# A change to a kernel

A Trainium2 kernel in Tile. Each change is traced through the code before it is run; then its result is given, and at the end why.

## The inputs

From the reference program:

~~~python
D_MODEL = 1024
BATCH = 1
SEQ = 256
DEPTH = 1
GRID_W = 64
NA_HEADS = 8
NA_HEAD_DIM = 64
NA_WIN_ROWS_MAX = 8
NA_WIN_COLS = 16
NA_WIDTH = NA_HEADS * NA_HEAD_DIM
MLA_HEADS = 8
MLA_Q_RANK = 256
MLA_KV_RANK = 128
MLA_NOPE_DIM = 64
MLA_ROPE_DIM = 32
MLA_V_DIM = 64
MLA_QK_DIM = MLA_NOPE_DIM + MLA_ROPE_DIM
MLA_WIDTH = MLA_HEADS * MLA_V_DIM
ROPE_THETA = 10000.0
ATTN_BLOCK = 128
IN_SPLITS = (NA_WIDTH, NA_WIDTH, NA_WIDTH, MLA_Q_RANK, MLA_KV_RANK, MLA_ROPE_DIM, D_MODEL, D_MODEL)
IN_COLS = 3 * NA_WIDTH + MLA_Q_RANK + MLA_KV_RANK + MLA_ROPE_DIM + 2 * D_MODEL
N_EXPERTS = 64
TOP_K = 8
N_GROUPS = 8
TOPK_GROUPS = 4
EXPERT_FF = 256
SHARED_FF = 256
ROUTED_SCALE = 2.5
MOE_CHUNK = 128
EPS = 1e-6
NEG_BIG = -1e30
DEPTH_2 = 2
CTX_LEN = 256
CHUNK = 128
A_HEADS = 4
A_HEAD_DIM = 128
A_W = A_HEADS * A_HEAD_DIM
B_GROUPS = 4
B_GROUP_DIM = 128
B_W = B_GROUPS * B_GROUP_DIM
AB_IN = 3 * A_W + 2 * B_W
AB_OUT = A_W + B_W
C_HEADS = 16
C_KV_HEADS = 4
C_HEAD_DIM = 64
def setup_inputs(seed=0):
    out = dict(first_inputs(seed))
    for name, value in second_inputs(seed + 1).items():
        if name != "x":
            out[name + "_2"] = value
    return out
def setup_inputs(seed=0):
    import zlib
    import numpy as np
    out = dict(_drawn_inputs(seed))
    spreads = {}
    factors = {'g_norm1': 8.0,
     'g_na_q': 8.0,
     'g_na_k': 8.0,
     'na_rpb': 8.0,
     'g_q_lat': 8.0,
     'w_uq': 3.748,
     'g_kv_lat': 8.0,
     'g_mla_q': 8.0,
     'g_mla_k': 8.0,
     'ctx_2': 4.189,
     'norm_g_2': 7.477,
     'ada_b_2': 3.0,
     'v_norm_g_2': 8.0,
     'spatial_b_2': 8.0,
     'sink_logit_2': 8.0,
     'final_g_2': 2.884}
    for name, (base, spread) in spreads.items():
        noise = np.random.default_rng([zlib.crc32(name.encode()), seed]).standard_normal(out[name].shape)
        drawn = base * np.exp(spread * noise) if base else spread * noise
        out[name] = __import__('jax').numpy.asarray(drawn.astype(out[name].dtype))
    for name, factor in factors.items():
        out[name] = (out[name] * factor).astype(out[name].dtype)
    return out
~~~

## The kernel

This version passes the check below. Parts that the changes do not touch are left out, as marked.

~~~python
import math
from contextlib import ExitStack
import numpy as np
import concourse.bass as bass
import concourse.tile as tile
from concourse import mybir
from concourse._compat import with_exitstack
F = mybir.dt.float32
R = mybir.dt.float32r
I32 = mybir.dt.int32
BF = mybir.dt.bfloat16
AF = mybir.ActivationFunctionType
# ... lines 13 to 21 left out
def kernel_body(ctx: ExitStack, tc: tile.TileContext, A, out, dbg=None):
# ... lines 23 to 26 left out
        if dbg is not None and name in dbg:
# ... lines 28 to 31 left out
    hlp = ctx.enter_context(tc.tile_pool(name="hlp", bufs=3))
    psum = ctx.enter_context(tc.tile_pool(name="psum", bufs=6, space=PSUM))
    psbg = ctx.enter_context(tc.tile_pool(name="psbg", bufs=2, space=PSUM))
# ... lines 35 to 65 left out
    def rsqrt(o, ss, n, mean):
# ... lines 67 to 72 left out
        for _ in range(3):
# ... lines 74 to 76 left out
    def rsqrt1(ss, mean):
# ... lines 78 to 82 left out
        for _ in range(3):
# ... lines 84 to 93 left out
        t = pool.tile([128, 2, 1024], R, name="hl", tag="hl")[:, :, :k * n].rearrange("p h (k n) -> p h k n", n=n)
# ... lines 95 to 100 left out
    class Dense:
        def __init__(self, pool, bufs=3, ahead=2):
            self.pool, self.bufs, self.ahead, self.live = pool, bufs, ahead, 0
            self.todo, self.ready = [], []
        def nat(self, act, w3, c0, w, evac, plan=None):
# ... lines 106 to 113 left out
            def run(parts):
                if "ps" not in job:
                    job["ps"] = [bank([128, 512], "ps_d") for _ in range(2)]
                done = []
                for q, t in parts:
# ... lines 119 to 123 left out
                    if q == nk // 2 - 1:
                        done.append(t)
# ... lines 126 to 128 left out
                for t in done:
# ... lines 130 to 132 left out
            for parts in plan:
                new = [q for q, _ in parts if q not in seen]
                seen.update(new)
                q = new[0] if new else None
                self.todo.append((q is not None and (lambda q=q: prep(q)), lambda parts=parts: run(parts)))
        def tr(self, act, w3, c0, evac):
# ... lines 139 to 143 left out
            def run(cb):
                if cb == 0:
                    job["ps"] = bank([128, 2, 256], "ps_dt")
                hl = job.pop(cb)
# ... lines 148 to 152 left out
            for cb in range(2):
                self.todo.append((lambda cb=cb: prep(cb), lambda cb=cb: run(cb)))
        def fill(self, n):
            while self.todo and len(self.ready) < n:
# ... lines 157 to 162 left out
                self.todo.pop(0)
                self.ready.append(run)
        def step(self, n=1):
            for _ in range(n):
# ... lines 167 to 169 left out
                run = self.ready.pop(0)
                self.fill(self.ahead)
                run()
        def flush(self):
            while self.todo or self.ready:
# ... lines 175 to 186 left out
    def transpose_rows(xn):
        r = []
        for k2 in range(4):
            ps = bank([128, 2, 256], "ps_t")
            for kk in range(2):
                k = 2 * k2 + kk
                for t in range(2):
                    T.transpose(ps[:, kk, 128 * t:128 * t + 128], xn[:, t, 128 * k:128 * k + 128], ident)
            r.append(ps)
        return r
    def affine_hl(pss, a, b, hl, pool):
        for k2 in range(4):
            f = pool() if callable(pool) else pool.tile([128, 2, 256], F, name="hfull", bufs=2)
            for kk in range(2):
                k = 2 * k2 + kk
                S.activation(f[:, kk], pss[k2][:, kk], AF.Identity, scale=a[:, k:k + 1], bias=b[:, k:k + 1])
            hi, lo = hl[0][:, 2 * k2:2 * k2 + 2], hl[1][:, 2 * k2:2 * k2 + 2]
# ... lines 204 to 209 left out
    def turn_tile(xn, t, a, b, hl, tmp, pk=False):
# ... lines 211 to 330 left out
    class Ada:
        def __init__(self):
            self.q = []
            self.gen = None
            for names, which in ((("shift1", "scale1"), 0), (("gate1", "shift2"), 0), (("scale2", "gate2"), 0),
                                 (("shift_0", "scale_0"), 1), (("gate_0", "gate_1"), 1), (("shift_1", "scale_1"), 1)):
                self.q.append(ada_group(names, which))
        def step(self, n=1):
            for _ in range(n):
                while self.q:
# ... lines 341 to 343 left out
                    except StopIteration:
                        self.q.pop(0)
        def until(self, name):
            while name not in cols:
# ... lines 348 to 422 left out
            t1 = wk.tile([128, 256], F, name="t1")
            V.tensor_tensor(t1, pf[g], gbT[:, g], OP.mult)
            split(yT[0][:, 4 + g], yT[1][:, 4 + g], t1)
        four_a(0)
        step(1)
        four_a(1)
        four_b(0)
        step(1)
        four_c(0)
        four_a(2)
        four_b(1)
        step(1)
        four_c(1)
        four_a(3)
        four_b(2)
        step(1)
        four_c(2)
        four_b(3)
        four_c(3)
        for h in range(4):
            ps = bank([128, 256], "ps_sv")
            for n in range(2):
                mm(ps[:, 128 * n:128 * n + 128], v[:, n, 128 * h:128 * h + 128], swt[:, h], True, True)
            V.scalar_tensor_tensor(sv[:, h].rearrange("p (n q) -> p n q", n=2), ps.rearrange("p (n q) -> p n q", n=2),
                                   vg[:, h:h + 1], sb[:, h].unsqueeze(1).to_broadcast([128, 2, 128]), op0=OP.mult, op1=OP.add)
            step(1)
        side()
        step(4)
        step(8)
    def residual(wk, x, gate, then=None):
        def f(t, c0, w, ps):
            tmp = wk.tile([128, 512], F, name="tmp")
            V.tensor_tensor(tmp, ps, gate[:, c0:c0 + w], OP.mult)
            (V if then and c0 else G).tensor_tensor(x[:, t, c0:c0 + w], x[:, t, c0:c0 + w], tmp, OP.add)
            if then and c0:
                then(t)
        return f
    f1 = ExitStack()
    fp = f1.enter_context(tc.tile_pool(name="fp", bufs=1))
    hT = hl_tiles(fp, 8, "hT")
    D = Dense(hlp)
    with ExitStack() as st:
        n0 = st.enter_context(tc.tile_pool(name="n0c", bufs=1))
        xn = n0.tile([128, 2, 1024], F, name="xn")
        for t in range(2):
            norm_tile(X[:, t], xn[:, t])
        ada.step(6)
        pss = transpose_rows(xn)
        ada.until("scale1")
        affine_hl(pss, cols["scale1"][:, 0], cols["shift1"][:, 0], hT, n0)
    class Stream:
        def __init__(self):
            self.items, self.dense, self.cut = [], [], 0
        def nat(self, act, w3, c0, w, evac):
            nk, job = w3.shape[1], {}
            def run(u, hl):
                if u == 0:
                    job["ps"] = [bank([128, 512], "ps_b", psbg) for _ in range(2)]
                for t in range(2):
                    for k in range(2):
                        mm3(job["ps"][t][:, :w], [a[:, 2 * u + k, 128 * t:128 * t + 128] for a in act],
                            (hl[0][:, k], hl[1][:, k]), u == 0 and k == 0, 2 * u + k == nk - 1)
                if 2 * u + 2 == nk:
                    for t in range(2):
                        evac(t, c0, w, job["ps"][t][:, :w])
            for u in range(nk // 2):
                self.add(w3[:, 4 * (u // 2):4 * (u // 2) + 4, c0:c0 + w], (4, w), slice(2 * (u % 2), 2 * (u % 2) + 2),
                         lambda hl, u=u: run(u, hl))
        def tr(self, act, w3, c0, evac):
            job = {}
            def run(u, hl):
                if u == 0:
                    job["ps"] = [bank([128, 256], "ps_bt", psbg) for _ in range(2)]
                for c in range(2):
                    for k in range(4):
                        mm3(job["ps"][c], [x[:, k, 128 * c:128 * c + 128] for x in hl], [a[:, 4 * u + k] for a in act],
                            u == 0 and k == 0, u == 1 and k == 3)
                if u == 1:
                    for c in range(2):
                        evac(c0 // 128 + c, job["ps"][c])
# ... lines 503 to 512 stand in the diff
                if self.cut % 2 == 0:
                    self.raw = load(view, dims)
                self.dense[self.cut] = (hl_unit(hlp, self.raw[:, rows]), run)
                self.cut += 1
        def step(self, n=1):
# ... lines 518 to 524 stand in the diff
                self.split(i + 1 + i % 2)
                hl, run = self.dense[i]
                self.dense[i] = None
                run(hl)
                self.split(i + 2 + i % 2)
        def flush(self):
            while self.items:
                self.step()
    def shared_items(B, pool):
        raw, ps = [], []
        sa_ = pool.tile([128, 512], F, name="f2").rearrange("p (a b) -> p a b", b=256)
        def up(i, c):
            if c == 0:
                raw.append(load(pk(A[("w_sh_gate", "w_sh_up")[i]][0]), (8, 256)))
                ps.append(bank([128, 2, 256], "ps_bt", psbg))
            for k in range(8):
                mm(ps[i][:, c], raw[i][:, k, 128 * c:128 * c + 128], hf[:, k], k == 0, k == 7)
            if c:
                if i == 0:
                    S.activation(sa_, ps[0], AF.Silu)
                else:
                    V.tensor_tensor(sa_, sa_, ps[1], OP.mult)
        def dn(n, t):
            if n == 0 and t == 0:
                raw.append(load(kp(A["w_sh_down"][0]), (2, 1024)))
            p = bank([128, 512], "ps_b", psbg)
            for j in range(2):
# ... lines 552 to 561 stand in the diff
        w_ab, w_o = kp(A["w_in_ab_2"][0]), kp(A["w_out_ab_2"][0])
        h = hl_tiles(late, 8, "hc")
        kc = late.tile([128, 2, 256], F, name="kc")
        y = mp2.tile([128, 8, 256], F, name="hf")
        cx = y.rearrange("p a b -> p (a b)").rearrange("p (t d) -> p t d", t=2)
        g = pool.tile([128, 4, 256], F, name="gc")
        st = {}
        def ctx_in():
            nc.gpsimd.dma_start(cx, A["ctx_2"][0].rearrange("(t p) d -> p t d", p=128))
        def half(name):
            if name is None or name not in st:
                st[name] = pool.tile([128, 2, 512], F, name="m4")
            return st[name]
        def norm(l):
            def stats():
                norm_rows(cx, cx, half(None).rearrange("p a b -> p (a b)"))
            def turn(k2):
                a, b = cols[f"scale_{l}"][:, 1], cols[f"shift_{l}"][:, 1]
                ps = bank([128, 2, 256], "ps_bt", psbg)
                f = pool.tile([128, 512], F, name="f2").rearrange("p (a b) -> p a b", b=256)
                for kk in range(2):
                    k = 2 * k2 + kk
                    for t in range(2):
                        T.transpose(ps[:, kk, 128 * t:128 * t + 128], cx[:, t, 128 * k:128 * k + 128], ident)
                    S.activation(f[:, kk], ps[:, kk], AF.Identity, scale=a[:, k:k + 1], bias=b[:, k:k + 1])
# ... lines 587 to 593 stand in the diff
            S.copy(half("xb")[:, t], ps)
        def ev_g(c, ps):
            S.activation(g[:, c % 4], ps, AF.Silu)
        def four_in():
            st["fc"] = pool.tile([128, 1280], F, name="c5")
            nc.gpsimd.dma_start(st["fc"], A["cfour"])
        def four(i):
            fc = st["fc"]
            if i > 0:
                pf = bank([128, 256], "ps_f2", psbg)
                mm(pf, fc[:, 1024:1152], st["af"][:, 0:256], True, False)
                mm(pf, fc[:, 1152:1280], st["af"][:, 256:512], False, True)
                V.tensor_tensor(y[:, 3 + i], pf, g[:, i - 1], OP.mult)
            if i < 4:
                ps = bank([128, 512], "ps_f", psbg)
                for t in range(2):
                    mm(ps, half("xb")[:, t, 128 * i:128 * i + 128], fc[:, 512 * t:512 * t + 512], t == 0, t == 1)
                st["af"] = pool.tile([128, 512], F, name="f2")
                S.copy(st["af"], ps)
        B.call(four_in)
        B.nat(h, w_ab, 1536, 512, ev_xb)
# ... lines 615 to 621 stand in the diff
            S.activation(half("v")[:, t], ps, AF.Identity, accum_out=st["sum"][:, 0, t:t + 1])
        def space_in():
            c5 = pool.tile([128, 1280], F, name="c5")
            st["sw"] = c5[:, :512].rearrange("p (h q) -> p h q", q=128)
            st["sb"] = c5[:, 512:1024].rearrange("p (h q) -> p h q", q=128)
            st["vg"] = c5[:, 1024:1028]
            nc.gpsimd.dma_start(st["sw"], A["spw"])
            nc.gpsimd.dma_start(st["sb"], A["spatial_b_2"].to_broadcast([128, 4, 128]))
            nc.gpsimd.dma_start(st["vg"], A["v_norm_g_2"].rearrange("o (h c) -> c (o h)", c=128))
        def ln():
            v, s2 = half("v"), st["sum"]
            V.tensor_scalar(s2[:, 0], s2[:, 0], 1.0 / 512, None, op0=OP.mult)
            for t in range(2):
                V.tensor_scalar(v[:, t], v[:, t], s2[:, 0, t:t + 1], None, op0=OP.subtract)
                S.activation(pool.tile([128, 512], F, name="f2"), v[:, t], AF.Square, accum_out=s2[:, 1, t:t + 1])
            r = small.tile([128, 2], F, name="rv")
            rsqrt(r, s2[:, 1], 2, 1.0 / 512)
            for t in range(2):
                V.tensor_scalar(v[:, t], v[:, t], r[:, t:t + 1], None, op0=OP.mult)
        def space():
            for h2 in range(2):
                ps = bank([128, 2, 256], "ps_sv", psbg)
                for hh in range(2):
                    i = 2 * h2 + hh
                    for n in range(2):
                        mm(ps[:, hh, 128 * n:128 * n + 128], half("v")[:, n, 128 * i:128 * i + 128], st["sw"][:, i], True, True)
                    V.scalar_tensor_tensor(y[:, i].rearrange("p (n q) -> p n q", n=2), ps[:, hh].rearrange("p (n q) -> p n q", n=2),
                                           st["vg"][:, i:i + 1], st["sb"][:, i].unsqueeze(1).to_broadcast([128, 2, 128]),
                                           op0=OP.mult, op1=OP.add)
        def ev_u(c, ps):
            V.tensor_tensor(g[:, c], ps, g[:, c], OP.mult)
            V.tensor_tensor(y[:, c], y[:, c], g[:, c], OP.mult)
        B.call(space_in)
        B.nat(h, w_ab, 512, 512, ev_v)
# ... lines 656 to 662 stand in the diff
            for i in range(4):
                split(h[0][:, 2 * i:2 * i + 2], h[1][:, 2 * i:2 * i + 2], y[:, 2 * i:2 * i + 2])
            ctx_in()
        def gate():
            gate0 = half("gate").rearrange("p a b -> p (a b)")
            expand(cols["gate_0"][:, 1], gate0, lambda: pool.tile([128, 512], F, name="f2").rearrange("p (a b) -> p a b", b=128))
        def ev_o(t, c0, w, ps):
            tmp = pool.tile([128, 512], F, name="f2")
# ... lines 671 to 677 stand in the diff
        def ev_kc(t, c0, w, ps):
            V.tensor_copy(kc[:, t], ps[:, 0:256])
            S.copy(vcat[:, t], ps[:, 256:512])
        def keys():
            ps = bank([128, 2, 256], "ps_bt", psbg)
            for c in range(2):
                for t in range(2):
                    T.transpose(ps[:, c, 128 * t:128 * t + 128], kc[:, t, 128 * c:128 * c + 128], ident)
# ... lines 686 to 692 stand in the diff
    def xt_tile(pool):
        return pool.tile([128, 2048], F, name="xt", bufs=1)
    w_in = kp(A["w_in"][0])
    sa = ExitStack()
    pa = sa.enter_context(tc.tile_pool(name="pa", bufs=1))
    vn = pa.tile([128, 2, 512], F, name="vn")
    qT = pa.tile([128, 4, 256], F, name="qT")
    kT = pa.tile([128, 4, 256], F, name="kT")
    vm = pa.tile([128, 2, 8, 64], F, name="vm")
    qmT = pa.tile([96, 8, 256], F, name="qmT")
    kmT = pa.tile([96, 8, 256], F, name="kmT")
    with ExitStack() as s1:
        p1 = s1.enter_context(tc.tile_pool(name="p1", bufs=1))
        wk = s1.enter_context(tc.tile_pool(name="wk_a", bufs=2))
        qk = xt_tile(mw1).rearrange("p (i t n) -> p i t n", i=2, t=2)
        qn, kn = qk[:, 0], qk[:, 1]
        ssq = p1.tile([128, 2, 2, 8], F, name="ssq")
        lat = p1.tile([128, 2, 416], F, name="lat")
        ssl = p1.tile([128, 2, 2], F, name="ssl")
        def ev_lat(t, c0, w, ps):
            V.tensor_copy(lat[:, t], ps)
            sq = wk.tile([128, 512], F, name="sq")
            S.activation(sq[:, :256], ps[:, :256], AF.Square, accum_out=ssl[:, 0, t:t + 1])
            S.activation(sq[:, 256:384], ps[:, 256:384], AF.Square, accum_out=ssl[:, 1, t:t + 1])
        def ev_qk(t, c0, w, ps):
            i = c0 // 512
            S.copy((qn, kn)[i][:, t], ps)
            sq = wk.tile([128, 512], F, name="sq")
            S.activation(sq, ps, AF.Square)
            V.tensor_reduce(ssq[:, i, t], sq.rearrange("p (h d) -> p h d", d=64), AX, OP.add)
        def ev_vn(t, c0, w, ps):
            V.tensor_copy(vn[:, t], ps)
        tab = p1.tile([128, 2, 2, 2, 16], F, name="tab")
        pp = s1.enter_context(tc.tile_pool(name="pp", bufs=1))
        posi = pp.tile([128, 2], I32, name="posi")
        nc.gpsimd.dma_start(posi, A["positions"].rearrange("o (t p) -> p (o t)", p=128))
        posf = pp.tile([128, 2], F, name="posf")
        V.tensor_copy(posf, posi)
        ang = pp.tile([128, 2, 16], F, name="ang")
        for t in range(2):
            V.tensor_scalar(ang[:, t], cst[:, C_INVF:C_INVF + 16], posf[:, t:t + 1], None, op0=OP.mult)
        two_pi = 2.0 * math.pi
        parts = []
        rest = two_pi
        for i in range(4):
            e = 2.0 ** (5 + 8 * i)
            c = math.floor(rest * e) / e if i < 3 else float(np.float32(rest))
            parts.append(c)
            rest -= c
        nf = pp.tile([128, 3, 2, 16], F, name="nf")
        ni = pp.tile([128, 2, 16], I32, name="ni")
        tmp = pp.tile([128, 2, 16], F, name="angt")
        big = 2.0 ** 14
        def turns(i, m):
            G.tensor_scalar(tmp, ang, 1.0 / (two_pi * m), None, op0=OP.mult)
            G.tensor_copy(ni, tmp)
            G.tensor_copy(nf[:, i], ni)
        def less(i, part, m):
            G.tensor_scalar(tmp, nf[:, i], -parts[part] * m, None, op0=OP.mult)
            G.tensor_tensor(ang, ang, tmp, OP.add)
        turns(0, big)
        less(0, 0, big)
        less(0, 1, big)
        turns(1, 1.0)
        less(1, 0, 1.0)
        less(0, 2, big)
        less(1, 1, 1.0)
        less(0, 3, big)
        less(1, 2, 1.0)
        less(1, 3, 1.0)
        turns(2, 1.0)
        for part in range(3):
            less(2, part, 1.0)
        G.tensor_scalar(ang, ang, 3.1415925, -3.1415925, op0=OP.min, op1=OP.max)
        G.tensor_scalar(tmp, ang, -1.0, None, op0=OP.mult)
        def finish_tab():
            V.tensor_tensor(tmp, tmp, ang, OP.max)
            V.tensor_scalar(tmp, tmp, -1.0, math.pi / 2, op0=OP.mult, op1=OP.add)
            for h in range(2):
                S.activation(tab[:, :, 0, h], tmp, AF.Sin)
# ... lines 773 to 812 left out
        def up(t):
# ... lines 814 to 834 left out
        up(0)
# ... lines 836 to 838 left out
        up(1)
# ... lines 840 to 880 left out
    py = pys.enter_context(tc.tile_pool(name="py", bufs=1, side="right"))
    yT = {n: hl_tiles(py, 4, "y_" + n) for n in ("na", "mla")}
    wk = sa.enter_context(tc.tile_pool(name="wk_c", bufs=2))
    units = [(kind, u, j, t) for u in range(2) for kind in ("na", "mla") for j in range(2) for t in range(2)]
# ... lines 885 to 888 left out
    def at_a(n):
        kind, u, j, t = units[n]
# ... lines 891 to 914 left out
    def at_c(n):
        kind, u, j, t = units[n]
        p, _ = ust.pop(n)
# ... lines 918 to 922 left out
            pt = hlp.tile([128, 2, 1024], R, name="hl", tag="hl").bitcast(F).rearrange("p j (i k n) -> p j i k n", i=2, k=2)
            pts.update({j: pt[:, j] for j in range(2)})
        S.copy(pts[j][:, :, :, 128 * t:128 * t + 128], ps)
    def at_d(n):
        kind, u, _, _ = units[n]
# ... lines 928 to 951 left out
    with ExitStack() as st:
# ... lines 953 to 972 left out
        def merge_t(k2):
            ps = bank([128, 2, 256], "ps_t")
            for kk in range(2):
                k = 2 * k2 + kk
                for t in range(2):
                    T.transpose(ps[:, kk, 128 * t:128 * t + 128], mg[:, t, 128 * k:128 * k + 128], ident)
            split(mT[0][:, 2 * k2:2 * k2 + 2], mT[1][:, 2 * k2:2 * k2 + 2], ps)
# ... lines 980 to 1015 left out
    def choose(sets, x=""):
# ... lines 1017 to 1020 left out
        for q, (e0, ne, i) in enumerate(sets):
# ... lines 1022 to 1025 left out
            r.append({"e0": e0, "ne": ne, "w": w})
# ... lines 1027 to 1031 left out
    def gather(c):
        r, sl, slb, sets, x, xt = c
        nq = len(sets)
        for k2 in range(4):
            ps = bank([128, 2, 256], "ps_g")
            for kk in range(2):
                k = 2 * k2 + kk
# ... lines 1039 to 1042 left out
            for kk in range(2):
                k = 2 * k2 + kk
# ... lines 1045 to 1052 left out
        for q, (e0, ne, _) in enumerate(sets):
# ... lines 1054 to 1057 left out
        for q, (_, ne, _) in enumerate(sets):
# ... lines 1059 to 1078 left out
    def turn(g):
        ps = bank([128, 2, 128], "ps_at")
        for j in range(2):
            T.transpose(ps[:, j], g["a"][:, j::2], ident)
        g["aT"] = mw.tile([128, 2, 128], F, name="aT")
        V.tensor_copy(g["aT"], ps)
    def down(g, dn, n, x=""):
        y, w = (xp[0] if x else mw).tile([128, 2, 512], R, name="y", bufs=1 if x else 2), g["w"]
        ps = bank([128, 512], "ps_dn")
        for j in range(2):
            for e in range(g["ne"]):
                mm(ps[w * e:w * e + w], g["aT"][:, j, w * e:w * e + w], dn[e][:, j, 512 * n:512 * n + 512], j == 0, j == 1)
# ... lines 1091 to 1115 left out
    def load_gu(ids, h):
        r = []
        for v in ids:
# ... lines 1119 to 1121 left out
            r.append(t)
# ... lines 1123 to 1129 left out
    def again(e0, ne, *sets):
        ids = places(e0, ne)
        for i in sets:
# ... lines 1133 to 1135 left out
            turn(q)
            dn = load_dn(ids)
            for n in range(2):
                down(q, dn, n, "x")
# ... lines 1140 to 1146 left out
    with ExitStack() as st:
# ... lines 1148 to 1172 left out
        def choice(t):
# ... lines 1174 to 1178 left out
            sel, selm, rep, top, gs, g8, gr, e8 = [rp.tile([128, n], F, name=f"r{i}_", bufs=2)
# ... lines 1180 to 1203 left out
        turned(0, 1, 2)
        r1 = rsqrt1(ss, 1.0 / 1024)
        V.tensor_scalar(acc[:, 1], X[:, 1], r1, None, op0=OP.mult)
        choice(0)
        parts(0)
        turned(1, 0, 0)
        turned(1, 1, 1)
        gates(0)
        choice(1)
        parts(1)
        cnt = bank([128, 65], "ps_p")
        mm(cnt[:, 0:64], onesb, M[:, 0], True, False)
        mm(cnt[:, 0:64], onesb, M[:, 1], False, True)
        for t in range(2):
            mm(cnt[0:64, 64:65], M[:, t], onesb[:, 0:1], t == 0, t == 1)
        mt = bank([64, 2, 128], "ps_mt")
        for t in range(2):
            mm(mt[:, t], M[:, t], identb, True, True)
        mT_ = rp.tile([64, 2, 128], BF, name="mT_")
        S.copy(mT_, mt)
        krow = rp.tile([64, 64], F, name="krow")
        kcol = rp.tile([64, 2], F, name="kcol")
        ec = rp.tile([64, 2], BF, name="ec")
        perm = rp.tile([64, 64], F, name="perm")
        permb = rp.tile([64, 64], BF, name="permb")
        V.scalar_tensor_tensor(kcol[:, 0:1], cnt[0:64, 64:65], 64.0, cst[0:64, C_COL + 1:C_COL + 2], op0=OP.mult, op1=OP.add)
        V.scalar_tensor_tensor(krow, cnt[0:64, 0:64], 64.0, cst[0:64, C_REV:C_REV + 64], op0=OP.mult, op1=OP.add)
        V.tensor_scalar(krow, krow, kcol[:, 0:1], None, op0=OP.is_gt)
        V.tensor_reduce(kcol[:, 1:2], krow, AX, OP.add)
        V.tensor_copy(ec[:, 0:1], cst[0:64, C_COL:C_COL + 1])
        V.tensor_copy(ec[:, 1:2], cnt[0:64, 64:65])
        V.tensor_scalar(permb, iota[0:64, 0:64], kcol[:, 1:2], None, op0=OP.is_equal)
        V.tensor_scalar(perm, iota[0:64, 0:64], kcol[:, 1:2], None, op0=OP.is_equal)
        pm = bank([128, 2, 64], "ps_m")
        for t in range(2):
            mm(pm[:, t], mT_[:, t], permb, True, True)
        po = bank([1, 2, 64], "ps_o")
        for i in range(2):
            mm(po[:, i], ec[:, i:i + 1], permb, True, True)
        ms = rp.tile([128, 2, 64], BF, name="ms")
        V.tensor_copy(ms, pm)
        pos = bank([128, 2, 64], "ps_p")
        mm(pos[:, 0], trib, ms[:, 0], True, True)
        mm(pos[:, 1], onesb, ms[:, 0], True, False)
        mm(pos[:, 1], trib, ms[:, 1], False, True)
        V.tensor_copy(order[:, 0:2], po)
        om = rp.tile([1, 5], F, name="om")
        V.tensor_scalar(om[:, 0:2], po[:, 1, 0:2], -32.0, None, op0=OP.add)
        V.tensor_scalar(om[:, 2:3], po[:, 1, FIXED:FIXED + 1], -96.0, None, op0=OP.add)
        V.tensor_scalar(om[:, 3:4], po[:, 1, ONES:ONES + 1], -32.0, None, op0=OP.add)
        V.tensor_copy(om[:, 4:5], po[:, 1, TWOS:TWOS + 1])
        V.scalar_tensor_tensor(posm, pos, 1.0, ms, op0=OP.add, op1=OP.mult)
        V.tensor_scalar(posm, posm, -1.0, None, op0=OP.add)
        chosen = choose(groups[0:2])
        gates(1)
        V.tensor_reduce(order[:, 1, 0:1], po[:, 1, 0:2], AX, OP.max)
        V.tensor_reduce(order[:, 2, 0:1], om, AX, OP.max)
        dump("gates", sc)
        scT = rp.tile([64, 2, 128], F, name="scT")
        ps = bank([64, 2, 128], "ps_mt")
        for t in range(2):
            T.transpose(ps[:, t], sc[:, t], ident)
        S.copy(scT, ps)
        fixed = []
        for e0, ne, _ in groups[:FIXED // 2]:
            ids = range(e0, e0 + ne)
            fixed.append([load_gu(ids, 0), load_gu(ids, 1), load_dn(ids)])
        ps = bank([128, 2, 64], "ps_gt")
        for t in range(2):
            mm(ps[:, t], scT[:, t], perm, True, True)
        V.tensor_copy(sc, ps)
        for i in range(3):
            V.tensor_copy(gp[:, :, :, i], sc)
            if i < 2:
                V.tensor_tensor(sc, sc, gp[:, :, :, i], OP.subtract)
        nxt = gather(chosen)
    frontst.close()
    late = ExitStack()
    ex = ExitStack()
    bga = late.enter_context(tc.tile_pool(name="bga", bufs=1))
    mw = ex.enter_context(tc.tile_pool(name="mw", bufs=2))
    bgst = ExitStack()
# ... lines 1286 to 1292 stand in the diff
        if n % 2 == 0:
            grp = nxt
        elif n + 1 < len(groups):
            pick = choose(groups[n + 1:n + 3])
        g = grp[n % 2]
# ... lines 1298 to 1304 stand in the diff
        if last:
            bg.split(len(bg.dense))
            for t in range(2):
                scatter_out(prev, t, 0)
        elif prev:
            scatter(prev, 0)
        behind(1)
        gate_up(g, fixed[n][1] if n < len(fixed) else load_gu(ids, 1), 1)
        if pick:
            nxt, pick = gather(pick), None
        behind(2)
        turn(g)
        if last:
            for t in range(2):
                scatter_out(prev, t, 1)
        elif prev:
            scatter(prev, 1)
        if n == len(groups) - 2:
            for t in range(2):
                G.tensor_tensor(acc[:, t], acc[:, t], g2, OP.mult)
                G.tensor_tensor(X[:, t], X[:, t], acc[:, t], OP.add)
        behind(3)
        dn = fixed[n][2] if n < len(fixed) else load_dn(ids)
        down(g, dn, 0)
        behind(4)
        down(g, dn, 1)
        prev = g
    bgst.close()
    xp.append(ex.enter_context(tc.tile_pool(name="xp", bufs=1)))
    with tc.If(number(order[0:1, 2, 0:1], engs, 256) > 32):
        V.memset(acc, 0.0)
        for e0 in range(FIXED, ONES):
            over(e0, 128, lambda cv: again(e0, 1, 1))
        for e0 in [*range(0, FIXED, 2), *range(ONES, TWOS, 2)]:
            def body(cv):
                again(e0, 2, 1)
                if 129 * (e0 + 1 - FIXED) <= 2048:
                    with tc.If(cv > 128):
                        again(e0, 2, 2, 3)
            over(e0, 64, body)
        for e0 in range(TWOS, 64, 4):
            over(e0, 32, lambda cv: again(e0, 4, 1))
        for t in range(2):
            V.tensor_tensor(acc[:, t], acc[:, t], g2, OP.mult)
            V.tensor_add(X[:, t], X[:, t], acc[:, t])
    pool_share[0] = 1
    ss = [small.tile([128, 1], F, name="ss_t", bufs=3) for _ in range(2)]
    junk = xt_tile(mw1)
    for n in range(2):
        scatter_out(prev, 0, n)
    S.activation(junk[:, 0:1024], X[:, 0], AF.Square, accum_out=ss[0])
    scatter_out(prev, 1, 0)
    r = [rsqrt1(ss[0], 1.0 / 1024)]
    scatter_out(prev, 1, 1)
    bg.step(1)
    S.activation(junk[:, 1024:2048], X[:, 1], AF.Square, accum_out=ss[1])
    ex.close()
    moe.close()
    dump("x2", X)
    with ExitStack() as st:
        tp = st.enter_context(tc.tile_pool(name="tp", bufs=1, side="right"))
        wk = st.enter_context(tc.tile_pool(name="wkt", bufs=2, side="right"))
        hT = hl_tiles(tp, 8, "hm")
        with ExitStack() as s2:
            mx = s2.enter_context(tc.tile_pool(name="mx", bufs=1, side="right"))
            gb = mx.tile([128, 1024], F, name="gb0")
            def head(D, xn):
                def turned(t):
                    V.tensor_scalar(xn[t], X[:, t], r[t], None, op0=OP.mult)
                    turn_tile(xn[t], t, cols["scale_0"][:, 0], cols["shift_0"][:, 0], hT, lambda: wk.tile([128, 512], F, name="tmp"))
                D.fill(1)
                turned(0)
                bg.flush()
                r.append(rsqrt1(ss[1], 1.0 / 1024))
                D.fill(3)
                turned(1)
                pool_share[0] = 0
            mixer(mx, wk, hT, residual(wk, X, gb), head, lambda: expand(cols["gate_0"][:, 0], gb, mx))
        late.close()
        dump("x3", X)
# ... lines 1385 to 1420 left out
        qrs = [qp.tile([128, 2, 512], F, name="qr", bufs=2) for _ in range(2)]
# ... lines 1422 to 1463 left out
        def w_a(n):
# ... lines 1465 to 1468 left out
            for j in range(2):
# ... lines 1470 to 1474 left out
                pss.append(ps)
# ... lines 1476 to 1491 left out
        def w_t(n):
            c, t = wunits[n]
            p = wst.pop(n)[0]
# ... lines 1495 to 1505 left out
        def w_d(c):
            a, v = c // 4, (c // 2) % 2
            ps = bank([128, 256], "ps_o")
            pt = wpt.pop(c)
# ... lines 1510 to 1542 left out
def _constants():
# ... lines 1544 to 1560 left out
    four = np.concatenate([csl, np.cos(ac) * n, -np.sin(ac) * n], 1).astype(f)
# ... lines 1562 to 1568 left out
    return {"cst": c, "cmask": msk.astype(f), "cfour": four, "crope": np.ascontiguousarray(rope)}
# ... lines 1570 to 1586 left out
def kernel(**inputs):
# ... lines 1588 to 1591 left out
    A = {n: nc.dram_tensor("in_" + n, a.shape, mybir.dt.from_np(a.dtype), kind="ExternalInput").ap()
         for n, a in arrays.items()}
# ... lines 1594 to 1596 left out
    r = _run(nc, [{"in_" + n: a for n, a in arrays.items()}], core_ids=[0])
    return r.results[0]["out_0"]
~~~

## The check

Each version is built for the chip and then run in the instruction-level simulator with its race detector on. The run must end, and the outputs must be finite and agree with the reference within bounds. A version can fail by a data race, a semaphore race, a deadlock, NaN or inf, wrong values, a read of memory that it has not written, or a refusal by the build. The simulator fills memory that was never written with NaN and refuses most reads of bytes that still belong to an earlier tile. Tile gives a tile its slot at its first write; tiles of one tag take their slots in the order in which the code first writes them, while other ready work may be reordered; a deadlock over slots is found when the kernel is built.

## Change 1, to the kernel above

~~~diff
--- before.py
+++ after.py
@@ -503,10 +503,12 @@
             for u in range(2):
                 self.add(w3[:, :, c0:c0 + 256], (8, 256), slice(4 * u, 4 * u + 4), lambda hl, u=u: run(u, hl))
         def add(self, view, dims, rows, run):
-            self.items.append(len(self.dense))
+            self.items.append((len(self.dense), 2.6))
             self.dense.append([view, dims, rows, run])
-        def call(self, f):
-            self.items.append(f)
+        def call(self, f, cost=1.0):
+            self.items.append((f, cost))
+        def left(self, keep):
+            return sum(c for _, c in self.items[:-keep])
         def split(self, n):
             while self.cut < min(n, len(self.dense)):
                 view, dims, rows, run = self.dense[self.cut]
@@ -518,7 +520,7 @@
             for _ in range(n):
                 if not self.items:
                     return
-                i = self.items.pop(0)
+                i = self.items.pop(0)[0]
                 if callable(i):
                     i()
                     continue
@@ -552,10 +554,10 @@
                 mm(p, sa_[:, j, 128 * t:128 * t + 128], raw[2][:, j, 512 * n:512 * n + 512], j == 0, j == 1)
             o = acc[:, t, 512 * n:512 * n + 512]
             V.tensor_add(o, o, p)
-        for f in (up, dn):
+        for f, c in ((up, 3.4), (dn, 1.7)):
             for i in range(2):
                 for j in range(2):
-                    B.call(lambda f=f, i=i, j=j: f(i, j))
+                    B.call(lambda f=f, i=i, j=j: f(i, j), c)
     def context_stream(pool, late):
         B = Stream()
         shared_items(B, pool)
@@ -587,7 +589,7 @@
                 split(h[0][:, 2 * k2:2 * k2 + 2], h[1][:, 2 * k2:2 * k2 + 2], f)
             B.call(stats)
             for k2 in range(4):
-                B.call(lambda k2=k2: turn(k2))
+                B.call(lambda k2=k2: turn(k2), 2.0)
         ctx_in()
         norm(0)
         def ev_xb(t, c0, w, ps):
@@ -615,7 +617,7 @@
         for c0 in (2048, 2304):
             B.tr(h, w_ab, c0, ev_g)
         for i in range(5):
-            B.call(lambda i=i: four(i))
+            B.call(lambda i=i: four(i), 2.5)
         def ev_v(t, c0, w, ps):
             if t == 0:
                 st["sum"] = small.tile([128, 2, 2], F, name="sum_v")
@@ -656,7 +658,7 @@
         B.call(ln)
         for c0 in (1024, 1280):
             B.tr(h, w_ab, c0, ev_g)
-        B.call(space)
+        B.call(space, 2.0)
         for c0 in (0, 256):
             B.tr(h, w_ab, c0, ev_u)
         def parts():
@@ -671,7 +673,7 @@
             V.tensor_tensor(tmp, ps, half("gate").rearrange("p a b -> p (a b)")[:, c0:c0 + w], OP.mult)
             G.tensor_tensor(cx[:, t, c0:c0 + w], cx[:, t, c0:c0 + w], tmp, OP.add)
         B.call(parts)
-        B.call(gate)
+        B.call(gate, 3.6)
         B.nat(h, w_o, 0, 512, ev_o)
         B.nat(h, w_o, 512, 512, ev_o)
         norm(1)
@@ -686,7 +688,7 @@
             V.tensor_copy(kcat[:, :, 0:256], ps)
         def g2_in():
             expand(cols["gate2"][:, 0], g2, lambda: pool.tile([128, 512], F, name="f2").rearrange("p (a b) -> p a b", b=128))
-        B.call(g2_in)
+        B.call(g2_in, 3.6)
         B.nat(h, w_c, 1024, 512, ev_kc)
         B.call(keys)
         return B
@@ -1286,7 +1288,7 @@
     bg = context_stream(bgst.enter_context(tc.tile_pool(name="bgb", bufs=1)), bga)
     KEEP = 3
     prev = pick = None
-    units, total = 0, len(bg.items) - KEEP
+    units, total = 0, bg.left(KEEP)
     for n, (e0, ne, _) in enumerate(groups):
         if n >= len(fixed):
             ids = places(e0, ne)
@@ -1298,7 +1300,7 @@
         g["first"] = n == 0
         done, units = units, units + 3 * ne
         def behind(i):
-            while len(bg.items) - KEEP > max(0, total * (1 - (done + i * (units - done) / 4) / 180)):
+            while bg.left(KEEP) > max(0, total * (1 - (done + i * (units - done) / 4) / 184)):
                 bg.step()
         gate_up(g, fixed[n][0] if n < len(fixed) else load_gu(ids, 0), 0)
         last = n == len(groups) - 1
~~~

### Trace

1. Hunks in order.
 - `add` and `call` append `(entry, cost)` tuples; `left(keep)` sums the costs of `items[:-keep]`.
 - `step` takes `pop(0)[0]`.
 - Shared items cost 3.4 (`up`) or 1.7 (`dn`).
 - `turn` costs 2.0, `four` 2.5, `space` 2.0, `gate` and `g2_in` 3.6; other calls 1.0; dense units 2.6.
 - `total` becomes `bg.left(KEEP)`; `behind` compares costs and divides by 184 instead of 180.
 - No tile, shape, engine or operand changes. Only the positions of background items among the expert groups move, and with them the lifetimes of "hl" tiles, load tiles and `psbg` banks.

2. Tuples. `i = self.items.pop(0)[0]` yields a function or an integer, so `callable(i)` and `self.dense[i]` work as before. `flush` tests only `self.items`. In `B.call(lambda f=f, i=i, j=j: f(i, j), c)` the lambda body ends at the comma, so `c` is the cost. The name `c` inside `up(i, c)` is its own parameter. Closed.

3. Can `behind` loop for ever? With three items left, `items[:-3]` is empty and `left` gives 0. The bound is at least 0 by `max(0, ...)`, and `0 > 0` is false. Each step removes one item, so the loop ends.

4. Totals. Item counts and costs run:
 - shared 8 items, 20.4; `norm(0)` 5, 9; `four_in` 1, 1;
 - `nat` 4, 10.4; two `tr` 4, 10.4; `four` 5, 12.5;
 - `space_in` 1, 1; `nat` 4, 10.4; `ln` 1, 1; two `tr` 4, 10.4;
 - `space` 1, 2; two `tr` 4, 10.4; `parts` 1, 1; `gate` 1, 3.6;
 - two `nat` 8, 20.8; `norm(1)` 5, 9; `g2_in` 1, 3.6; `nat` 4, 10.4; `keys` 1, 1.
 Together there are 63 items and a cost of 148.3. The kept three (`nat` u=2, u=3, `keys`) cost 6.2, so the new total is 142.1 against the old 60.

5. Is `g2` written before `G.tensor_tensor(acc[:, t], acc[:, t], g2, OP.mult)` at `n == len(groups) - 2`? The list of groups is left out. The overflow loops cover all 64 experts, ending in fours from `TWOS`, which gives 192 units; the old 180 is 192 less one group of four. That group is a pair with `done` 180 and `units` 186; `behind(4)` of the last group of four stands at 174, before it. The bound is 142.1 × 10/184 = 7.72. With `g2_in` pending, `left` is 3.6 + 2.6 + 2.6 = 8.8, above 7.72, so `g2_in` is stepped and 5.2 remains. The old bound was 60 × 6/180 = 2, the same position. The write of `g2` is emitted before its reader, and Tile orders the two. All `dn` additions into `acc` are far earlier in the stream.

6. End of the group before that of the `g2` reader. There `behind(4)`, at 180, has bound 142.1 × 4/184 = 3.09. From 5.2, u=0 has been stepped by then and 2.6 remains. Previously the bound was 0 and u=1 was also done. So u=1 of the last `nat` now crosses into the next group, which is the real difference.

7. What does `bg.split(len(bg.dense))` do now? Dense units number 4+4+4+4+4+8+4 = 32, and the last `nat` holds 28 to 31. Stepping 28 runs `split(29)`, the matmuls, then `split(30)`: unit 29 is cut and live. Step 29, now one group later, runs `split(31)` and `split(32)`, which cut 30 and 31, so in the last group this line again does nothing. Previously step 29 had cut all 32 and this line did nothing.

8. Would three live units fit `hlp` with `bufs=3`? The visible allocation is one `[128, 2, 1024]` R tile tagged "hl" per unit of 2 × 512 columns. Unit 31 takes the slot of 28, whose readers were emitted in step 28 of the group before. No slot waits on a later item. In the last group the code before `behind(1)` is `scatter_out(prev, t, 0)`, whose body is left out. Its visible neighbour `down` takes its tile from `mw`/`xp`, and nothing printed in the loop takes an "hl" tile outside the stream. No cycle is shown.

9. The raw load for 30 and 31 is made at cut 30 and read by both `hl_unit` calls inside that one step. It follows `gate_up(..., 0)`, which has consumed its weights, and precedes `load_gu(ids, 1)`. No load is held across it.

10. The group from 180 to 186. `behind(1)` is at 180 + 1.5 = 181.5, bound 1.93; 2.6 exceeds it, so 29 is stepped: `split(31)` and `split(32)` cut 30 and 31, and the run frees 29. Then `left` is 0. The three kept items remain, as before, so `bgst.close()`, `bg.step(1)` and `bg.flush()` meet the same state. Those items write `kc`, `vcat` and `kcat`; their evacuations and `keys` take nothing from the closed `bgb` pool.

11. Load tiles held between items could close a slot cycle: `raw[2]` lives from `dn(0,0)` to `dn(1,1)` while expert loads intervene. The rate is now 142.1/184 = 0.772 per unit. With groups of two, `up(0,0)` falls at 1.5, `up(0,1)` at 4.5 (left 138.7 against 138.62), `up(1,0)` at 9 and `up(1,1)` at 13.5. The `dn` items fall near 18, 21, 22.5 and 25.5, a hold of 7.5 units. Before, they ran from 13.5 to 22.5, a hold of 9 units. An expert needs three loads for three units, so with groups of two this hold shrinks. The new `up` hold of about 4.5 units is below that too. The depth of the load pool and `FIXED` are left out; three 8 KiB tiles per expert make many preloaded groups implausible in 224 KiB.

12. A middle trip: units 90 to 96 allow about 4.6 of cost, one or two items. Background tiles "f2", "m4" and "c5" have one slot each, but only stream items use them, and their mutual order is unchanged. The two `psbg` banks held by a `nat` over four items see no other printed user, and they were already held past the loop's end for u=2 and u=3. PSUM accumulation groups keep their own banks: the start flag stays on `u == 0 and k == 0`. The Trainium skill's PSUM page warns that a `first_mm` in the same bank and quadrant clears another group's bits; here the two open groups sit in separate `bank` tiles, and expert matmuls use `psum`.

13. Arithmetic on data is the same; only the place of additions into `acc` among the scatters may move, a rounding effect. The riskiest new state is the cut of 30 and 31 one group later, closed by `bufs=3` and by step 28's reads being already emitted; `g2` before its reader is closed by 8.8 > 7.72. The forecast is a pass, with the unseen load-pool depth and `scatter_out` as the remaining doubt.

Verdict before the run: it passes the check (chance of passing: 90 in 100).

### Result

The version passed the check.

## Why change 1 passed

A near version deadlocked:

~~~text
DeadlockException: Deadlock detected!
Tile hl_6719 (needed by I-6720, InstTensorCopy from kernel.py::90) is waiting for a slot of tag 'hl' (without tag= or offset=, a tile's tag is its name) of pool 'hlp' (bufs=3); all of that tag's slots are held by hl_6147, hl_6168, hl_6716.
If the tiles on a line above must be live at the same time, raise bufs= for their tag or give some of them another tag.
  line 1595, in kernel: with tile.TileContext(nc) as tc:
~~~

From that version to this one (the hunks that bear on the fault; 7 others are left out):

~~~diff
--- before.py
+++ after.py
@@ -504,8 +504,10 @@
                 self.add(w3[:, :, c0:c0 + 256], (8, 256), slice(4 * u, 4 * u + 4), lambda hl, u=u: run(u, hl))
         def add(self, view, dims, rows, run):
-            self.items.append(len(self.dense))
+            self.items.append((len(self.dense), 2.6))
             self.dense.append([view, dims, rows, run])
-        def call(self, f):
-            self.items.append(f)
+        def call(self, f, cost=1.0):
+            self.items.append((f, cost))
+        def left(self, keep):
+            return sum(c for _, c in self.items[:-keep])
         def split(self, n):
             while self.cut < min(n, len(self.dense)):
@@ -1285,7 +1287,7 @@
     bgst = ExitStack()
     bg = context_stream(bgst.enter_context(tc.tile_pool(name="bgb", bufs=1)), bga)
-    KEEP = 5
+    KEEP = 3
     prev = pick = None
-    units, total = 0, len(bg.items) - KEEP
+    units, total = 0, bg.left(KEEP)
     for n, (e0, ne, _) in enumerate(groups):
         if n >= len(fixed):
@@ -1299,5 +1301,5 @@
         done, units = units, units + 3 * ne
         def behind(i):
-            while len(bg.items) - KEEP > max(0, total * (1 - (done + i * (units - done) / 4) / 180)):
+            while bg.left(KEEP) > max(0, total * (1 - (done + i * (units - done) / 4) / 184)):
                 bg.step()
         gate_up(g, fixed[n][0] if n < len(fixed) else load_gu(ids, 0), 0)
~~~

The riskiest place is `bg.split(len(bg.dense))` in the last group, which makes an "hl" tile for every dense unit not yet cut, from `hlp` with `bufs=3`. In the step of dense unit 27, `self.split(i + 1 + i % 2)` makes 28 and `self.split(i + 2 + i % 2)` makes 29, so units 30 and 31 fit only if 28 has run.

`while bg.left(KEEP) > ...` ensures that here. With `KEEP = 3` the bound at 180, before the last two groups, is 142.1 × 4/184 = 3.09. The 5.2 left exceeds it, so 28 runs. `behind(1)` of the next group runs 29, whose step makes 30 and 31, so only these two are live in the last group.

The near version has `KEEP = 5`. All four units of the last `nat` and `keys` stay queued, and 28 and 29 are unread when the split makes 30 and 31. The message fits: hl_6147 and hl_6168 are likely 28 and 29, hl_6716 is 30, and the waiting hl_6719 is 31. The run that would free a slot is emitted only after the loop, behind the stuck tile.

The rule, that one tag's live tiles cannot exceed its `bufs`, comes from the message; the counts come from the code.

On a chip. No chip run of this version is shown, and a pass in the simulator leaves that open.

The trace in hindsight. The forecast was right. Steps 7 and 8 decided it: 28 and 29 have run, and 30 and 31 are the live units in the last group, within three slots.

Step 7 is false in "then `split(30)`: unit 29 is cut". Step 27 already ran `split(30)`, since 27 + 2 + 1 = 30, so 28 and 29 were both cut before 28 ran. The live units in the last group are unaffected.

Recounted and correct: 63 items, cost 148.3, total 142.1, bounds 7.72, 3.09 and 1.93, and, for groups of two, the holds of 9 and 7.5 units.

Step 5's groups and step 11's load-pool argument rest on left-out lines. Step 8 rests partly on the unseen `scatter_out`. The pass settles the load-pool and `scatter_out` doubts for the build and simulator.

To carry over. When a change moves work items between loop trips and a later line prefetches all that remain, count the prefetched units still unread at that line, including those cut ahead by earlier steps, against the tag's `bufs`.
